# A change to a kernel

A Trainium2 kernel in raw Bass. Each change is traced through the code before it is run; then its result is given, and at the end why.

## The inputs

From the reference program:

~~~python
D_MODEL = 1024
BATCH = 1
SEQ = 512
DEPTH = 1
CHUNK = 64
D_MIX = D_MODEL
SSD_WIDTH = D_MIX // 2
ATTN_WIDTH = D_MIX - SSD_WIDTH
SSD_HEAD_DIM = 64
SSD_HEADS = SSD_WIDTH // SSD_HEAD_DIM
SSD_GROUPS = 2
SSD_HPG = SSD_HEADS // SSD_GROUPS
SSD_STATE = 128
SSD_CONV = 4
SSD_CHUNK = CHUNK
XBC_DIM = SSD_WIDTH + 2 * SSD_GROUPS * SSD_STATE
ATTN_HEAD_DIM = 64
ATTN_HEADS = ATTN_WIDTH // ATTN_HEAD_DIM
LEFT_CHUNKS = 8
BAND = (LEFT_CHUNKS + 1) * CHUNK
MAX_REL = 128
N_REL = 2 * MAX_REL + 1
FFN_DIM = 2816
FFN_CONV = 3
ADA_DIM = 6 * D_MODEL
IN_SIZES = (SSD_WIDTH, XBC_DIM, SSD_HEADS, ATTN_WIDTH, ATTN_WIDTH, ATTN_WIDTH)
IN_DIM = sum(IN_SIZES)
IN_SPLITS = [int(v) for v in np.cumsum(IN_SIZES)[:-1]]
EPS = 1e-6
N_HEADS_ATTN = 8
N_KV_HEADS = 2
HEAD_DIM_ATTN = 64
ATTN_GROUP = N_HEADS_ATTN // N_KV_HEADS
WINDOW = 128
ATTN_BLOCK = WINDOW
N_REL_BUCKETS = 32
REL_MAX_DISTANCE = 128
N_HEADS_MLSTM = 4
HEAD_DIM_MLSTM = 128
MLSTM_CHUNK = 64
CONV_WIDTH = 5
N_GROUPS = 4
def setup_inputs(seed=0):
    out = dict(first_inputs(seed))
    for name, value in second_inputs(seed + 1).items():
        if name != "x":
            out[name + "_2"] = value
    return out
def setup_inputs(seed=0):
    import zlib
    import numpy as np
    out = dict(_drawn_inputs(seed))
    spreads = {}
    factors = {'norm1_g_2': 2.852,
     'attn_q_gain_2': 8.0,
     'attn_k_gain_2': 8.0,
     'attn_sink_2': 8.0,
     'mlstm_conv_b_2': 62.773,
     'mlstm_out_gain_2': 24.881,
     'merge_b_2': 21.411,
     'b_router_expert_2': 15.778,
     'norm2_g_2': 8.0,
     'b_router_group_2': 6.636}
    for name, (base, spread) in spreads.items():
        noise = np.random.default_rng([zlib.crc32(name.encode()), seed]).standard_normal(out[name].shape)
        drawn = base * np.exp(spread * noise) if base else spread * noise
        out[name] = __import__('jax').numpy.asarray(drawn.astype(out[name].dtype))
    for name, factor in factors.items():
        out[name] = (out[name] * factor).astype(out[name].dtype)
    return out
~~~

## The kernel

This version passes the check below. Parts that the changes do not touch are left out, as marked.

~~~python
import math
from contextlib import ExitStack
import numpy as np
import concourse.bass as bass
from concourse import mybir
F32 = mybir.dt.float32
I32 = mybir.dt.int32
U32 = mybir.dt.uint32
ALU = mybir.AluOpType
ACT = mybir.ActivationFunctionType
AX = mybir.AxisListType.X
ds = bass.ds
P = 128
T = 512
NT = T // P
D = 1024
KD = D // P
EPS = 1e-6
NEG = -1e30
HEADS = 8
HD = 64
FFN = 2816
FT = FFN // P
MAX_REL = 128
Z0, XBC0, DT0, Q0, K0, V0 = 0, 512, 1536, 1544, 2056, 2568
QA0, KA0, QM0, KM0, VM0, OM0, GM0, MG0 = 0, 512, 768, 1280, 1792, 2304, 2816, 2832
WIN = 128
BUCKETS = 32
MH = 4
E = 32
EF = 512
CAP = 64
OVB = (2 * T) // CAP - 1
ROWS = 3072
assert ROWS >= (E + OVB) * CAP
COLS = {}
# ... lines 37 to 42 left out
NCOL = _at
ROWP = {}
# ... lines 45 to 49 left out
NROW = _at
# ... lines 51 to 63 left out
def two_blocks(nc, a, out, dbg=None, stop="end"):
    ctx = ExitStack()
    with ctx:
        def sb(name, shape, dt=F32):
            return ctx.enter_context(nc.sbuf_tensor(name, shape, dt))
        def sem(name):
            return ctx.enter_context(nc.semaphore(name))
        bank = [ctx.enter_context(nc.psum_tensor(f"bank{i}", [P, 512], F32)) for i in range(8)]
        SLOT = 4096
# ... lines 73 to 76 left out
        W = 16896
# ... lines 78 to 97 left out
        def view(base, at, *shape):
            n = int(np.prod(shape))
            v = base[:, at:at + n]
            if len(shape) == 1:
                return v
            if len(shape) == 2:
                return v.rearrange("p (a b) -> p a b", b=shape[1])
            return v.rearrange("p (a b c) -> p a b c", b=shape[1], c=shape[2])
        sm_at = [0]
        def sm(*shape):
            at = sm_at[0]
            sm_at[0] += int(np.prod(shape))
            assert sm_at[0] <= 960
            return view(small, at, *shape)
        def col(name, i=0, n=1):
            at, w = COLS[name]
            return cols[:, at + i:at + i + n]
        def row(name, i=0, n=None):
            at, w = ROWP[name]
            return rows[:, at + i:at + i + (w if n is None else n)]
# ... lines 118 to 124 left out
        T1 = view(arena, 4120, HEADS, 256)
# ... lines 126 to 135 left out
        H = view(arena, 14360, 512)
# ... lines 137 to 149 left out
        T2 = view(arena, 11824, HEADS, 384)
# ... lines 151 to 169 left out
        def slot(i, k, n):
            return ws[i][:, 0:k * n].rearrange("p (k n) -> p k n", n=n)
        dtr = sm(NT, 8)
        dtv = sm(NT, 8)
        adt = sm(NT, 8)
        acs = sm(NT, 8)
        nacs = sm(NT, 8)
        tot = sm(NT, 8)
        ea = sm(NT, 8)
        dte = sm(NT, 8)
        cd = sm(NT, 8)
        expa = sm(8)
        lp = [sm(64) for _ in range(4)]
        nmax = sm(3)
        asum = sm(3)
        arec = sm(3)
        esk = sm(3)
        ssq = sm(4)
        rsq = sm(4)
        gt = sm(NT, 16)
        lf = sm(NT, 8)
        Ft = sm(NT, 8)
        vt = sm(NT, 8)
        nM = sm(NT, 8)
        em = sm(NT, 8)
        dn = sm(4)
        gk = sm(2)
        eps = sm(1)
        one = sm(1)
        quad = sm(1)
        def scratch(name, shape):
            return nc.dram_tensor(name, shape, F32, kind="Internal").ap()
        ext1 = scratch("ext1", (8, 383))
        ext2 = scratch("ext2", (8, 512))
        skew1 = scratch("skew1", (P, HEADS, 383))
        skew2 = scratch("skew2", (P, HEADS, 512))
        xs_d = scratch("xs_d", (ROWS, D))
        ys_d = scratch("ys_d", (ROWS, D))
        names = """ld_cols ld_x ld_rows ld_small ld_tab ld_rel e1_rdy ext1_w ld_T1 ext2_w ld_T2
        consts zeroed t1_masked cact_rdy cwide_rdy ada_used ada_row ada_full mod_rdy h_part
        nsq nsum nvar nroot h_rdy
        dense_full act_free dve_free pads dt_full dt_raw
        s_full s_bias p_max p_exp p_norm pt_full pt_ev o_full o_ev
        conv_rdy conv_silu lx_rdy lx_exp alog_exp dta a_full a_rdy a_exp at_full at_rdy e2_rdy row_var row_root
        xs_full xs_ev b_full b_ev cb_full cb_rdy r_full seg_rdy seg_exp mt_rdy xd_rdy y_full y_rdy y_sq y_nrm yt_full yt_ev h_upd
        up_full up_first up_g up_silu up_free up_seq dn_full dn_free
        gt_full gt_rdy f_full vt_rdy vr_full scan_rdy mk_full m_rdy m_exp
        qsq qsum qvar qroot qn_rdy swapped ms_full dgm_rdy u_full wd_rdy w_exp w_rdy n_full hm_rdy hm_sq hm_fin hmt_full hmt_ev
        mg_full mg_sig mg_free u_rdy
        xk_full xk_ev xk_sq htok_rdy xg_rdy lg_full lg_rdy lg_exp top_rdy oh_rdy rank_full slots_rdy tab_rdy scattered
        ld_xs xt_full xt_ev g_full uu_full sil_rdy he_rdy yy_full yy_ev y_st
        ht_full ht_ev ov_w ov_xs ov_st stored comb out_st
        vseq pseq """.split()
        S = {n: sem(n) for n in names}
        landed = [sem(f"landed{i}") for i in range(6)]
        gath = [sem(f"gathered{t}") for t in range(NT)]
        owners, home = [], []
        def groups(n, who, banks=(0, 1, 2, 3)):
            first = len(owners)
            owners.extend(who[i % len(who)] for i in range(n))
            home.extend(banks[(first + i) % len(banks)] for i in range(n))
            return first
        G_XBC = groups(8, "AV")
        G_Z = groups(4, "A", (2, 3))
        G_V = groups(4, "A", (2, 3))
        G_K = groups(4, "A", (2, 3))
        G_Q = groups(4, "A", (2, 3))
        G_WS = groups(8, "V", (0, 1))
        G_WA = groups(8, "V")
        G_QA = groups(4, "AV")
        G_KA = groups(1, "A")
        G_VA = groups(1, "V")
        G_QM = groups(8, "AV")
        G_VM = groups(4, "AV")
        G_OM = groups(4, "A")
        G_WO2 = groups(8, "V")
        def emptied(g):
            who = owners[g]
            return (S["act_free"] if who == "A" else S["dve_free"]), owners[:g + 1].count(who)
        loads = [0] * 6
        ATT1 = [(h, q, 0, q + 1) for h in range(HEADS) for q in range(NT)]
        ATT2 = [(h, q, max(q - 1, 0), min(q + 1, NT - 1) - max(q - 1, 0) + 1) for h in range(HEADS) for q in range(NT)]
        NI = len(ATT1)
        R = {}
# ... lines 254 to 272 left out
        QBANK = (4, 6, 7, 4, 6)
# ... lines 274 to 286 left out
        def src_of(g):
            b = bank[home[g]][:, :]
            return b.rearrange("p (h d) -> p h d", d=P) if G_VM <= g < G_VM + 4 else b
# ... lines 290 to 292 left out
        def on(st):
            return stages.index(st) <= last
        def slab(w, n):
            return w[n * P:(n + 1) * P, :]
# ... lines 297 to 300 left out
            def load(tag, i, src, after=None):
                if after is not None:
                    sp.wait_ge(*after)
                sp.dma_start(ws[i][:, 0:src.shape[1]], src).then_inc(landed[i], 16)
                loads[i] += 1
                arrived[tag] = (landed[i], 16 * loads[i])
            def dense(g):
                return (S["dense_full"], g)
# ... lines 309 to 314 left out
                def ada(j, i, n):
                    load(("ada", j), i, slab(a["w_ada"], j), (S["ada_used"], n))
# ... lines 317 to 337 left out
                def up(n, i, after):
                    load(("up", i), i, slab(wu, n), after)
# ... lines 340 to 379 left out
                def gate_of(e):
                    return wg[ds(e * P, P), :]
                def up_of(e):
                    return wu[ds(e * P, P), :]
                def down_of(e):
                    return wd[ds(e * P, P), :]
# ... lines 386 to 418 left out
        def _(pe):
            def full_k(bk, lhs, rhs, n_k=KD, sl=None):
                dst = bank[bk][:, :] if sl is None else sl
                for k in range(n_k):
                    ins = pe.matmul(dst, lhs(k), rhs(k), start=(k == 0), stop=(k == n_k - 1))
                return ins
            def come(tag):
                pe.wait_ge(*arrived[tag])
            def free(g):
                before = [i for i in range(g) if home[i] == home[g]]
                if before:
                    pe.wait_ge(*emptied(before[-1]))
            def feature(g, w, c0, src=None, parts=None):
                src = hT if src is None else src
                free(g)
                for k in range(KD):
                    if parts is not None:
                        pe.wait_ge(S["h_part"], parts + k + 1)
                    ins = pe.matmul(bank[home[g]][:, :], w[:, k, c0:c0 + P], src[:, k, :], start=(k == 0), stop=(k == KD - 1))
                ins.then_inc(S["dense_full"], 1)
            def token(g, w, t):
                free(g)
                full_k(home[g], lambda k: hT[:, k, t * P:(t + 1) * P], lambda k: w[:, k, :]).then_inc(S["dense_full"], 1)
            def ada_rows(j):
                come(("ada", j))
                if j == 0:
                    pe.wait_ge(S["cwide_rdy"], 1)
                if j >= 2:
                    pe.wait_ge(S["ada_row"], j - 1)
                bk = 4 + j % 2
                w = slot(ada_slot[j], KD, 512)
                for k in range(KD):
                    g = slice(32 * (k % 4), 32 * (k % 4) + 32)
                    ins = pe.matmul(bank[bk][g, :], cwide[:, k, :], w[:, k, :], start=(k < 4), stop=(k >= 4))
                ins.then_inc(S["ada_used"], 1)
            def ada_cols(j):
                pe.wait_ge(S["ada_row"], j + 1)
                acc_ = arow[:, j % 2, :]
                for c in range(4):
                    m = 4 * j + c
                    ins = pe.matmul(bank[7][:, m:m + 1], acc_[:, c * P:(c + 1) * P], quad, start=True, stop=True)
                ins.then_inc(S["ada_full"], 1)
            def norm_sums(n):
                pe.wait_ge(S["nsq"], n + 1)
                full_k(0, lambda k: ones[:, :], lambda k: hT[:, k, :], sl=bank[6][:, :]).then_inc(S["nsum"], 1)
            def attention(items, first, q_of, k_of, v_of, nblk, pT, between=None):
                def scores(i):
                    h, q, k0, n = items[i]
                    x = first + i
                    if x >= 2:
                        pe.wait_ge(S["s_bias"], x - 1)
                    pe.matmul(bank[4 + x % 2][:, 0:n * P], q_of(h, q), k_of(h, k0, n), start=True, stop=True)\
                      .then_inc(S["s_full"], 1)
                def turn(i):
                    h, q, k0, n = items[i]
                    x = first + i
                    pe.wait_ge(S["p_norm"], x + 1)
                    if x >= 2:
                        pe.wait_ge(S["pt_ev"], x - 1)
                    for b in range(n):
                        ins = pe.transpose(bank[6 + x % 2][:, b * P:(b + 1) * P], nblk[:, x % 3, b * P:(b + 1) * P],
                                           ident[:, :])
                    ins.then_inc(S["pt_full"], 1)
                def values(i):
                    h, q, k0, n = items[i]
                    x = first + i
                    pe.wait_ge(S["pt_ev"], x + 1)
                    if i % 8 == 0 and x >= 16:
                        pe.wait_ge(S["o_ev"], x // 8 - 1)
                    po = HD * (h % 2)
                    dst = bank[2 + (x // 8) % 2][po:po + HD, q * P:(q + 1) * P]
                    for b in range(n):
                        ins = pe.matmul(dst, v_of(h, k0 + b), pT[:, x % 2, b * P:(b + 1) * P], start=(b == 0), stop=(b == n - 1))
                    ins.then_inc(S["o_full"], 1)
                scores(0)
                scores(1)
                for i in range(NI):
                    if i + 2 < NI:
                        scores(i + 2)
                    turn(i)
                    if i >= 1:
                        values(i - 1)
                    if between:
                        between(i)
                values(NI - 1)
# ... lines 504 to 511 left out
                def xbc(c):
                    if c % 4 == 0:
                        come(f"xbc{c // 4}")
                    feature(G_XBC + c, slot(3 * (c // 4), KD, 512), (c % 4) * P, parts=0 if c == 0 else None)
# ... lines 516 to 569 left out
                def fill(n):
                    for _ in range(n):
                        next(more)
                def sums():
                    pe.wait_ge(S["dta"], 1)
                    pe.wait_ge(S["dt_raw"], 1)
                    pe.matmul(bank[6][:, 0:32], tri[:, :], adt.rearrange("p t e -> p (t e)"), start=True, stop=True)
                    pe.matmul(bank[6][:, 32:64], ones[:, :], adt.rearrange("p t e -> p (t e)"), start=True, stop=True)\
                      .then_inc(S["a_full"], 1)
                    pe.wait_ge(S["ada_row"], 11)
                    for t in range(NT):
                        ins = pe.matmul(bank[4][0:HEADS, t * P:(t + 1) * P], adt[:, t, :], tri[:, :], start=True, stop=True)
                    ins.then_inc(S["at_full"], 1)
# ... lines 583 to 610 left out
                def decays(c):
                    if c == 0:
                        pe.wait_ge(S["at_rdy"], 1)
                        pe.wait_ge(S["ada_row"], 12)
                    else:
                        pe.wait_ge(S["seg_rdy"], c)
                    for e in range(HEADS):
                        ins = pe.matmul(bank[4 + e // 4][:, (e % 4) * P:(e % 4 + 1) * P],
                                        ident[0:HEADS, e:e + 1].to_broadcast([HEADS, P]), acsT[:, c * P:(c + 1) * P],
                                        start=True, stop=True)
                    ins.then_inc(S["r_full"], 1)
                def states(c):
                    pe.wait_ge(S["xd_rdy"], c + 1)
                    if c == 0:
                        pe.wait_ge(S["cb_rdy"], 2)
                    else:
                        pe.wait_ge(S["h_upd"], c)
                    for g in range(2):
                        gs = slice(g * 256, (g + 1) * 256)
                        pe.matmul(bank[7][:, gs], Btok[:, c, g * P:(g + 1) * P], xde2[c % 2][:, gs], start=True, stop=True)
# ... lines 631 to 643 left out
                def turn_y(c):
                    pe.wait_ge(S["y_nrm"], c + 1)
                    if c >= 1:
                        pe.wait_ge(S["yt_ev"], c)
                    for f in range(4):
                        ins = pe.transpose(bank[1][:, f * P:(f + 1) * P], y[:, f * P:(f + 1) * P], ident[:, :])
                    ins.then_inc(S["yt_full"], 1)
# ... lines 651 to 685 left out
                def out_ssd(i):
                    m, k = i // 4, i % 4
                    if i == 0:
                        pe.wait_ge(S["yt_ev"], NT)
                        come("wo0")
                        come("wo1")
                    if k == 0:
                        free(G_WS + m)
                    ins = pe.matmul(bank[home[G_WS + m]][:, :], wo[m // 4][:, k, (m % 4) * P:(m % 4 + 1) * P], yT[:, k, :],
                                    start=(k == 0), stop=(k == 3))
                    if k == 3:
                        ins.then_inc(S["dense_full"], 1)
# ... lines 698 to 702 left out
            if on("wout"):
                for m in range(KD):
                    free(G_WA + m)
                    for k in range(4, KD):
                        if m == 0:
                            pe.wait_ge(S["o_ev"], k - 3)
                        if m in (2, 3):
                            pe.wait_ge(S["o_ev"], 4)
                        ins = pe.matmul(bank[home[G_WA + m]][:, :], wo[m // 4][:, k, (m % 4) * P:(m % 4 + 1) * P],
                                        yT[:, k, :], start=(k == 4), stop=(k == KD - 1))
# ... lines 713 to 716 left out
                def up_slab(j, landed_at, reuse):
                    pe.wait_ge(landed[j], landed_at)
                    w = slot(j, KD, 512)
                    for c in range(4):
                        if reuse is not None:
                            pe.wait_ge(S["up_free"], reuse + (c + 1))
                        half = (c % 2) * 256 + (c // 2) * P
                        full_k(4 * j + c, lambda k: w[:, k, half:half + P], lambda k: hT[:, k, :]).then_inc(S["up_full"], 1)
# ... lines 725 to 735 left out
                def down_tile(j, landed_at, reuse):
                    pe.wait_ge(landed[2 + j], landed_at)
                    if reuse is not None:
                        pe.wait_ge(S["dn_free"], reuse)
                    w = slot(2 + j, FT, P)
                    full_k(j, lambda k: w[:, k, :], lambda k: actT[:, k, :], n_k=FT).then_inc(S["dn_full"], 1)
# ... lines 742 to 751 left out
            if on("proj2"):
# ... lines 753 to 763 left out
                for i, tag in enumerate(("qm", "km")):
# ... lines 765 to 769 left out
                    for n in ((0, 1, 2), (3, 4))[i]:
                        if n >= 3:
                            pe.wait_ge(S["qvar"], n - 2)
                        pe.matmul(bank[QBANK[n]][:, :], block1[:, :], sq2[:, n, :], start=True, stop=True).then_inc(S["qsum"], 1)
                for i, (tag, g0) in enumerate((("vm", G_VM), ("om", G_OM))):
                    come(tag)
# ... lines 776 to 787 left out
                def k2(h, k0, n):
                    po, kv = HD * (h % 2), h // 4
                    src = qaT[:, 4, :] if kv == h % 2 else kaS
                    return src[po:po + HD, k0 * P:(k0 + n) * P]
# ... lines 792 to 794 left out
            if on("mlstm"):
                pe.wait_ge(S["dta"], 2)
                pe.wait_ge(S["o_ev"], 8)
                for t in range(NT):
                    for d in range(2):
# ... lines 800 to 819 left out
                def spread(x):
                    pe.wait_ge(S["dgm_rdy"], x + 1)
                    if x >= 2:
                        pe.wait_ge(S["w_exp"], 4 * (x - 1))
                    pe.matmul(bank[x % 2][:, :], ones[:, :], dgm[:, :, :], start=True, stop=True).then_inc(S["u_full"], 1)
                def turn_head(h):
                    pe.wait_ge(S["hm_fin"], h + 1)
                    for half in range(2):
                        if h or half:
                            pe.wait_ge(S["hmt_ev"], 2 * h + half)
                        for i in range(2):
                            ins = pe.transpose(bank[2 + i][:, 258:258 + P], hm[:, 2 * half + i, :], ident[:, :])
                        ins.then_inc(S["hmt_full"], 1)
                spread(0)
                for x in range(2 * MH):
                    h, d = x // 2, x % 2
                    if d == 0:
                        if h >= 1:
                            pe.wait_ge(S["w_rdy"], 8 * h)
                        for j in range(NT):
                            pe.matmul(bank[4 + j][:, :], mconv[:, 4 + h, j * P:(j + 1) * P], mconv[:, h, :],
                                      start=True, stop=True).then_inc(S["ms_full"], 1)
                    if x + 1 < 2 * MH:
                        spread(x + 1)
# ... lines 844 to 906 left out
            if on("end"):
                base = [arrived[(n, b)][1] for b in range(2) for n in ("eg", "eu", "ed")]
                def both_k(n_k, lhs, rhs, dst):
                    for k in range(n_k):
                        for b in range(2):
                            ins = pe.matmul(dst[b * CAP:(b + 1) * CAP, :], lhs(b, k), rhs(b, k), start=(k == 0),
                                            stop=(k == n_k - 1))
                    return ins
                def turn_rows():
                    for x in range(2):
                        for f in range(4):
                            ins = pe.transpose(bank[x][:, f * P:(f + 1) * P], xsr[:, (4 * x + f) * P:(4 * x + f + 1) * P],
                                               ident[:, :])
                        ins.then_inc(S["xt_full"], 1)
                def turn_inner():
                    for f in range(4):
                        ins = pe.transpose(bank[4][:, f * P:(f + 1) * P], hE[:, f * P:(f + 1) * P], ident[:, :])
                    ins.then_inc(S["ht_full"], 1)
                def pair(p, first, last):
                    pe.wait_ge(S["xt_ev"], p * 2 + 2)
                    for half, full in enumerate(("g_full", "uu_full")):
# ... lines 928 to 972 left out
        def bmid(v, n):
            return v.unsqueeze(1).to_broadcast([v.shape[0], n, v.shape[1]])
        def blast(v, n):
            return v.unsqueeze(len(v.shape)).to_broadcast(list(v.shape) + [n])
        @block.vector
        def _(ve):
            done = {n: 0 for n in S}
            def tell(ins, name):
                ins.then_inc(S[name], 1)
                done[name] += 1
                return done[name]
            def own(name):
                ve.wait_ge(S[name], done[name])
            def seq(ins):
                tell(ins, "vseq")
                own("vseq")
            def empty(g):
                dst, f = dest[g]
                ve.wait_ge(S["dense_full"], g + 1)
                if f == 1.0:
                    ins = ve.tensor_copy(dst, src_of(g))
                else:
                    ins = ve.tensor_scalar(dst, src_of(g), f, None, ALU.mult)
                tell(ins, "dve_free")
            def empties(g0, n):
                for g in range(g0, g0 + n):
                    if owners[g] == "V":
                        empty(g)
            def norm_var(n):
                ve.wait_ge(S["nsum"], n + 1)
                tell(ve.tensor_scalar(rs, bank[6][:, :], 1.0 / D, EPS, ALU.mult, ALU.add), "nvar")
# ... lines 1004 to 1030 left out
            def conv(src, dst, f, taps, name, n_f):
                seq(ve.tensor_scalar(dst[:, f, :], src[:, f, 0:T], col(name, f), None, ALU.mult))
                for j in range(1, taps):
                    ins = ve.scalar_tensor_tensor(dst[:, f, :], src[:, f, j:j + T], col(name, j * n_f + f), dst[:, f, :],
                                                  ALU.mult, ALU.add)
                    if j < taps - 1:
                        seq(ins)
                tell(ins, "conv_rdy")
            def empties_conv(g0, *args, after={}):
                for f in range(KD):
                    if owners[g0 + f] == "V":
                        empty(g0 + f)
                        own("dve_free")
                    else:
                        ve.wait_ge(*emptied(g0 + f))
                    conv(args[0], args[1], f, *args[2:])
                    if f in after:
                        after[f]()
            def attention(items, first, bias, P_, out_of, sink, between=None):
                def masked_max(i):
                    h, q, k0, n = items[i]
                    x = first + i
                    ve.wait_ge(S["s_full"], x + 1)
                    if x >= 3:
                        ve.wait_ge(S["pt_full"], x - 2)
                    sc, p = bank[4 + x % 2], P_[:, x % 3, :]
                    tell(bias(h, q, n, sc, p), "s_bias")
                    own("s_bias")
                    m = nmax[:, x % 3:x % 3 + 1]
                    if sink:
                        seq(ve.tensor_reduce(m, p[:, 0:n * P], AX, ALU.max))
                        tell(ve.tensor_scalar(m, m, row("sink", h, 1), -1.0, ALU.max, ALU.mult), "p_max")
                    else:
                        tell(ve.tensor_reduce(m, p[:, 0:n * P], AX, ALU.max, negate=True), "p_max")
                def normalize(i):
                    h, q, k0, n = items[i]
                    x = first + i
                    b = slice(x % 3, x % 3 + 1)
                    ve.wait_ge(S["p_exp"], x + 1)
                    if sink:
                        seq(ve.tensor_tensor(asum[:, b], asum[:, b], esk[:, b], ALU.add))
                    seq(ve.reciprocal(arec[:, b], asum[:, b]))
                    tell(ve.tensor_scalar(P_[:, x % 3, 0:n * P], P_[:, x % 3, 0:n * P], arec[:, b], None, ALU.mult), "p_norm")
                def take(j):
                    ve.wait_ge(S["o_full"], first + 8 * j + 8)
                    tell(ve.tensor_copy(out_of(j), bank[2 + (first // 8 + j) % 2][:, :]), "o_ev")
                masked_max(0)
                for i in range(NI):
                    if i + 1 < NI:
                        masked_max(i + 1)
                    normalize(i)
                    if i % 8 == 3 and i > 8:
                        take(i // 8 - 1)
                    if between:
                        between(i)
                take(NI // 8 - 1)
            ve.wait_ge(S["consts"], 1)
            ve.tensor_reduce(quad, ident[:, ::32], AX, ALU.add)
            ve.wait_ge(S["cact_rdy"], 1)
            tell(ve.tensor_copy(cwide, blast(cact[:, :], 32)), "cwide_rdy")
            def ada_taken(j):
                ve.wait_ge(S["ada_used"], j + 1)
                if j >= 2:
                    ve.wait_ge(S["ada_full"], j - 1)
                tell(ve.tensor_copy(arow[:, j % 2, :], bank[4 + j % 2][:, :]), "ada_row")
# ... lines 1096 to 1125 left out
            if on("ssd"):
# ... lines 1127 to 1156 left out
                def heads(v):
                    return v.rearrange("p (e d) -> p e d", d=HD)
                def inputs(c):
                    if c >= 2:
                        ve.wait_ge(S["y_full"], c - 1)
                    seq(ve.tensor_tensor(heads(xdt2[c % 2]), heads(xstok[:, c, :]), blast(dtv[:, c, :], HD), ALU.mult))
                    tell(ve.tensor_tensor(heads(xde2[c % 2]), heads(xdt2[c % 2]), blast(dte[:, c, :], HD), ALU.mult), "xd_rdy")
                def exponents(c):
                    ve.wait_ge(S["r_full"], c + 1)
                    for e in range(HEADS):
                        ins = ve.tensor_scalar(Mt2[c % 2][:, e, :], bank[4 + e // 4][:, (e % 4) * P:(e % 4 + 1) * P],
                                               nacs[:, c, e:e + 1], 0.0, ALU.add, ALU.min)
                    tell(ins, "seg_rdy")
                def y_turned(c):
                    ve.wait_ge(S["yt_full"], c + 1)
                    tell(ve.tensor_tensor(yT[:, 0:4, c * P:(c + 1) * P], bank[1][:, :].rearrange("p (f t) -> p f t", t=P),
                                          blast(col("ssd_norm", 0, 4), P), ALU.mult), "yt_ev")
                inputs(0)
                exponents(0)
                for c in range(NT):
# ... lines 1177 to 1179 left out
                    tell(ve.tensor_tensor(Mt[:, 4:8, :], Mt[:, 4:8, :], bmid(CBm[:, c, 1, :], 4), ALU.mult), "mt_rdy")
                    own("mt_rdy")
                    if c + 1 < NT:
                        inputs(c + 1)
                    if c >= 1:
                        y_turned(c - 1)
                    if c + 1 < NT:
                        exponents(c + 1)
                    seq(ve.tensor_tensor(heads(y2), heads(xstok[:, c, :]), blast(row("d_skip"), HD), ALU.mult))
                    ve.wait_ge(S["y_full"], c + 1)
                    if c == 0:
                        tell(ve.tensor_copy(H, bank[7][:, :]), "h_upd")
                    else:
                        seq(ve.tensor_tensor(heads(H), heads(H), blast(cd[:, c, :], HD), ALU.mult))
                        tell(ve.tensor_tensor(H, H, bank[7][:, :], ALU.add), "h_upd")
                        own("h_upd")
                    seq(ve.tensor_tensor(y2, y2, bank[0][:, :], ALU.add))
                    if c >= 1:
                        seq(ve.tensor_tensor(heads(y), heads(bank[6][:, :]), blast(ea[:, c, :], HD), ALU.mult))
                        seq(ve.tensor_tensor(y2, y, y2, ALU.add))
                    own("h_upd")
                    tell(ve.tensor_tensor(y, y2, ztok[:, c, :], ALU.mult), "y_rdy")
                    ve.wait_ge(S["y_sq"], c + 1)
                    tell(ve.tensor_scalar(rsq[:, 0:1], ssq[:, 0:1], 1.0 / 512, EPS, ALU.mult, ALU.add), "row_var")
                    ve.wait_ge(S["row_root"], c + 1)
                    seq(ve.reciprocal(rsq[:, 0:1], rsq[:, 0:1]))
                    tell(ve.tensor_scalar(y, y, rsq[:, 0:1], None, ALU.mult), "y_nrm")
                y_turned(NT - 1)
            if on("att"):
                ve.wait_ge(S["t1_masked"], 1)
                own("mod_rdy")
                def bias1(h, q, n, sc, p):
                    if q == 0:
                        return ve.tensor_tensor(p[:, 0:P], sc[:, 0:P], T1[:, h, P:2 * P], ALU.add)
                    far = (q - 1) * P
                    if far:
                        ve.tensor_scalar(p[:, 0:far], sc[:, 0:far], row("rel_far", h, 1), None, ALU.add)
                    return ve.tensor_tensor(p[:, far:far + 2 * P], sc[:, far:far + 2 * P], T1[:, h, :], ALU.add)
                def added(m):
                    ve.wait_ge(S["dense_full"], G_WS + m + 1)
                    tell(ve.scalar_tensor_tensor(xT[:, m, :], bank[home[G_WS + m]][:, :], mod[:, 16 + m:17 + m],
                                                 xT[:, m, :], ALU.mult, ALU.add), "dve_free")
                def out_ssd(i):
                    if i % 4 == 1 and i >= 5:
                        added(i // 4 - 1)
                attention(ATT1, 0, bias1, pr, lambda j: yT[:, 4 + j, :], False, between=out_ssd)
                added(KD - 1)
                own("dve_free")
            if on("wout"):
                own("mod_rdy")
                for m in range(KD):
                    ve.wait_ge(S["dense_full"], G_WA + m + 1)
                    tell(ve.scalar_tensor_tensor(xT[:, m, :], bank[home[G_WA + m]][:, :], mod[:, 16 + m:17 + m],
                                                 xT[:, m, :], ALU.mult, ALU.add), "dve_free")
            if on("ffn"):
                own("dve_free")
                seq(ve.scalar_tensor_tensor(aff[:, :], mod[:, 32:40], 1.0, col("norm_ffn", 0, 8), ALU.add, ALU.mult))
                norm(1, aff, mod[:, 24:32], hT)
                def scal(name, i):
                    return cols[:, ds(i + COLS[name][0], 1)] if not isinstance(i, int) else col(name, i)
# ... lines 1240 to 1267 left out
            if on("norm2"):
                ve.tensor_scalar(mnf, tri[:, :], -NEG, NEG, ALU.mult, ALU.add)
                seq(ve.tensor_scalar(mnb, trib[:, :], -NEG, NEG, ALU.mult, ALU.add))
                norm(2, col("final_norm", 0, 8), None, xT)
                norm(3, col("norm1", 0, 8), None, hT)
            if on("proj2"):
# ... lines 1274 to 1277 left out
                def q_variances(lo, hi):
                    for i in range(lo, hi):
                        ve.wait_ge(S["qsum"], i + 1)
                        tell(ve.tensor_scalar(sq2[:, i, :], bank[QBANK[i]][:, :], 1.0 / HD, EPS, ALU.mult, ALU.add), "qvar")
                def q_normed(i):
                    ve.wait_ge(S["qroot"], i + 1)
                    seq(ve.reciprocal(sq2[:, i, :], sq2[:, i, :]))
                    gain = gk[:, 1:2] if i == 4 else gk[:, 0:1]
                    tell(ve.scalar_tensor_tensor(qaT[:, i, :], qaT[:, i, :], gain, sq2[:, i, :], ALU.mult, ALU.mult), "qn_rdy")
                empties_conv(G_QM, mraw, mconv, 5, "ml_cw", 8, after={4: lambda: q_variances(0, 3)})
                q_variances(3, 5)
                own("dve_free")
                q_normed(0)
                q_normed(1)
                for t in range(NT):
                    if owners[G_VM + t] == "V":
                        empty(G_VM + t)
                        if t < NT - 1:
                            q_normed(2)
                            q_normed(3)
                q_normed(4)
                ve.wait_ge(S["gt_full"], 1)
                tell(ve.tensor_tensor(gt, bank[5][:, 0:64].rearrange("p (t e) -> p t e", e=16), bmid(row("gate_b"), NT), ALU.add),
                     "gt_rdy")
            if on("att2"):
                own("dve_free")
                own("conv_rdy")
                ve.wait_ge(S["ld_T2"], 16)
                def bias2(h, q, n, sc, p):
                    j0 = P if q == 0 else 0
                    return ve.tensor_tensor(p[:, 0:n * P], sc[:, 0:n * P], T2[:, h, j0:j0 + n * P], ALU.add)
                attention(ATT2, NI, bias2, pr2, lambda j: yaT[:, j, :], True)
            if on("mlstm"):
                flat = lambda v: v.rearrange("p t e -> p (t e)")
                g5 = gt.rearrange("p t (d k h) -> p t d k h", d=2, k=2)
                fx, ix = lp[3][:, 32:64], lp[2][:, 32:64]
                own("gt_rdy")
                for t in range(NT):
                    ve.tensor_copy(fx[:, t * 8:t * 8 + 8].rearrange("p (d h) -> p d h", d=2), g5[:, t, :, 1, :])
                    ins = ve.tensor_copy(ix[:, t * 8:t * 8 + 8].rearrange("p (d h) -> p d h", d=2), g5[:, t, :, 0, :])
                seq(ins)
                l = log1p_exp(fx, 32)
                tell(ve.scalar_tensor_tensor(flat(lf), fx, 0.0, l, ALU.min, ALU.subtract), "dta")
                ve.wait_ge(S["f_full"], 1)
                seq(ve.tensor_copy(flat(Ft), bank[0][:, 0:32]))
                tell(ve.tensor_tensor(flat(vt), ix, flat(Ft), ALU.subtract), "vt_rdy")
                ve.wait_ge(S["vr_full"], 1)
                for d in range(2):
                    seq(ve.tensor_copy(rowv[0:4, d, :], bank[1 + d][0:4, :]))
                    r = rowv[0:4, d, :] if d == 0 else rowv[0:4, d, ::-1]
                    tell(ve.tensor_tensor_scan(r, r, r, 0.0, ALU.max, ALU.max), "scan_rdy")
                ve.wait_ge(S["mk_full"], 1)
                seq(ve.tensor_scalar(flat(nM), bank[3][:, 0:32], -1.0, None, ALU.mult))
                tell(ve.tensor_tensor(flat(em), flat(Ft), flat(nM), ALU.subtract), "m_rdy")
                ve.wait_ge(S["m_exp"], 1)
                def diagonals(x):
                    ci = 4 * (x % 2) + x // 2
                    if x >= 1:
                        ve.wait_ge(S["u_full"], x)
                    tell(ve.tensor_tensor(dgm, bmid(ident[:, :], NT),
                                          nM[:, :, ci:ci + 1].to_broadcast([P, NT, P]), ALU.mult), "dgm_rdy")
                def masked(x):
                    d, ci = x % 2, 4 * (x % 2) + x // 2
                    ve.wait_ge(S["u_full"], x + 1)
                    if x >= 2:
                        ve.wait_ge(S["n_full"], x - 1)
                    for j in range(NT):
                        b = slice(j * P, (j + 1) * P)
                        tell(ve.scalar_tensor_tensor(Wm2[d][:, j, b], bank[d][:, b], vt[:, j, ci:ci + 1],
                                                     mnf if d == 0 else mnb, ALU.add, ALU.add), "wd_rdy")
# ... lines 1348 to 1431 left out
                    ins = ve.tensor_tensor(R["em"][:, t, :].rearrange("p (g e) -> p g e", e=8),
                                           R["lg"][:, t, 4:36].rearrange("p (g e) -> p g e", e=8),
                                           blast(R["g1"][:, t, :], 8), ALU.add)
# ... lines 1435 to 1479 left out
            if on("end"):
                n2 = col("norm2", 0, 8)
                def rows_turned(p):
                    for x in range(2):
                        ve.wait_ge(S["xt_full"], p * 2 + (x + 1))
                        ve.tensor_tensor(xsT[:, 4 * x:4 * x + 4, :], bank[x][:, :].rearrange("p (f t) -> p f t", t=P),
                                         blast(n2[:, 4 * x:4 * x + 4], P), ALU.mult).then_inc(S["xt_ev"], 1)
                def pair(p, first, last):
                    ve.wait_ge(S["sil_rdy"], p + 1)
                    ve.wait_ge(S["uu_full"], p + 1)
                    if not first:
                        ve.wait_ge(S["ht_full"], p)
                    ve.tensor_tensor(hE, sg, bank[3][:, :], ALU.mult).then_inc(S["he_rdy"], 1)
                    if not last:
                        rows_turned(p + 1)
# ... lines 1495 to 1519 left out
        def _(ac):
            done = {n: 0 for n in S}
            def act(dst, src, f, name=None, **kw):
                ins = nc.scalar.activation(dst, src, f, **kw)
                if name:
                    ins.then_inc(S[name], 1)
                    done[name] += 1
            def own(name):
                ac.wait_ge(S[name], done[name])
            def empty(g, f=ACT.Copy):
                dst, fac = dest[g]
                ac.wait_ge(S["dense_full"], g + 1)
                act(dst, src_of(g), f, "act_free", scale=fac)
            def empties(g0, n):
                for g in range(g0, g0 + n):
                    if owners[g] == "A":
                        empty(g)
            def norm(n):
                act(hT[:, :, :], xT[:, :, :], ACT.Square, "nsq")
                ac.wait_ge(S["nvar"], n + 1)
                act(rs, rs, ACT.Sqrt, "nroot")
            def attention(items, first, P_, PT_, sink, between=None):
                def exps(i):
                    h, q, k0, n = items[i]
                    x = first + i
                    b = slice(x % 3, x % 3 + 1)
                    ac.wait_ge(S["p_max"], x + 1)
                    if sink:
                        act(esk[:, b], row("sink", h, 1), ACT.Exp, bias=nmax[:, b])
                    act(P_[:, x % 3, 0:n * P], P_[:, x % 3, 0:n * P], ACT.Exp, "p_exp", bias=nmax[:, b], accum_out=asum[:, b])
                def turned(i):
                    h, q, k0, n = items[i]
                    x = first + i
                    ac.wait_ge(S["pt_full"], x + 1)
                    if x >= 2:
                        ac.wait_ge(S["o_full"], x - 1)
                    act(PT_[:, x % 2, 0:n * P], bank[6 + x % 2][:, 0:n * P], ACT.Copy, "pt_ev")
                exps(0)
                for i in range(NI):
                    if i + 1 < NI:
                        exps(i + 1)
                    turned(i)
                    if between:
                        between(i)
            ac.dma_start(rows[:, :], a["rows"].partition_broadcast(P)).then_inc(S["ld_rows"], 16)
# ... lines 1565 to 1573 left out
            ac.wait_ge(S["ld_rel"], 16)
            act(e1[:, 0:127], e1[:, 127:128].to_broadcast([HEADS, 127]), ACT.Copy, "e1_rdy")
            own("e1_rdy")
            ac.dma_start(ext1, e1).then_inc(S["ext1_w"], 16)
            ac.wait_ge(S["ext1_w"], 16)
            ac.dma_start(skew1, ext1.unsqueeze(0).to_broadcast([P, HEADS, 383])).then_inc(S["ext1_w"], 16)
            ac.wait_ge(S["ld_rows"], 16)
            act(expa, row("a_log"), ACT.Exp, "alog_exp")
            ac.wait_ge(S["e2_rdy"], 1)
            ac.dma_start(ext2[:, :], e2[0:8, :]).then_inc(S["ext2_w"], 16)
            if on("proj"):
                def silu(f):
                    ac.wait_ge(S["conv_rdy"], f + 1)
                    act(xbcT[:, f, :], xbcT[:, f, :], ACT.Silu, "conv_silu", bias=col("ssd_cb", f))
                def ada_taken(j):
                    ac.wait_ge(S["ada_used"], j + 1)
                    ac.wait_ge(S["ada_full"], j - 1)
                    act(arow[:, j % 2, :], bank[4 + j % 2][:, :], ACT.Copy, "ada_row")
# ... lines 1592 to 1609 left out
                ac.wait_ge(S["ext2_w"], 16)
                ac.dma_start(skew2, ext2.unsqueeze(0).to_broadcast([P, HEADS, 512])).then_inc(S["ext2_w"], 16)
            if on("ssd"):
                ac.wait_ge(S["lx_rdy"], 1)
# ... lines 1614 to 1618 left out
                def rows_in(t):
                    ac.wait_ge(S["xs_full"], t + 1)
                    act(xstok[:, t, :], bank[1][:, :], ACT.Copy, "xs_ev")
                def decay(c):
                    ac.wait_ge(S["seg_rdy"], c + 1)
                    act(Mt2[c % 2], Mt2[c % 2], ACT.Exp, "seg_exp")
                def root(c):
                    ac.wait_ge(S["y_rdy"], c + 1)
                    act(y2, y, ACT.Square, "y_sq", accum_out=ssq[:, 0:1])
                    ac.wait_ge(S["row_var"], c + 1)
                    act(rsq[:, 0:1], rsq[:, 0:1], ACT.Sqrt, "row_root")
# ... lines 1630 to 1664 left out
            if on("ffn"):
                ac.wait_ge(*emptied(G_WA + 7))
                norm(1)
                def slab(n, j):
                    for c in range(4):
                        tile = n * 2 + (c // 2 + (FT if c % 2 else 0))
                        w2 = col("ffn_cw", tile + 2 * (2 * FT)) if isinstance(n, int) else \
                            cols[:, ds(tile + (4 * FT + COLS["ffn_cw"][0]), 1)]
                        ac.wait_ge(S["up_full"], n * 4 + (c + 1))
                        if not isinstance(n, int) or n >= 2:
                            ac.wait_ge(S["up_g"], n * 2 + (c // 2 - 3))
                        nc.scalar.activation(acc[:, j, c, :], bank[4 * j + c][:, :], ACT.Copy, scale=w2).then_inc(S["up_first"], 1)
                        if c % 2:
                            ac.wait_ge(S["up_free"], n * 4 + c)
                            nc.scalar.activation(acc[:, j, c - 1, :], acc[:, j, c - 1, :], ACT.Silu).then_inc(S["up_silu"], 1)
# ... lines 1680 to 1690 left out
            if on("proj2"):
                ac.wait_ge(S["ext2_w"], 32)
                ac.wait_ge(S["dn_full"], 8)
                ac.dma_start(T2, bass.AP(tensor=skew2.tensor, offset=127, ap=[[HEADS * 512 - 1, P], [512, HEADS], [1, 384]])).then_inc(S["ld_T2"], 16)
                empties(G_QA, G_QM - G_QA)
                own("act_free")
                ac.wait_ge(*emptied(G_QA + 3))
                act(sq2, qaT, ACT.Square, "qsq")
                empties(G_QM, G_VM - G_QM)
                for i in range(5):
                    ac.wait_ge(S["qvar"], i + 1)
                    act(sq2[:, i, :], sq2[:, i, :], ACT.Sqrt, "qroot")
                empties(G_VM, G_OM - G_VM)
                for t in range(NT):
                    ac.wait_ge(S["dense_full"], G_OM + t + 1)
                    act(omtok[:, t, :], bank[home[G_OM + t]][:, :], ACT.Sigmoid, "act_free")
            if on("att2"):
                for f in range(KD):
                    ac.wait_ge(S["conv_rdy"], KD + f + 1)
                    act(mconv[:, f, :], mconv[:, f, :], ACT.Silu, "conv_silu", bias=col("ml_cb", f))
                attention(ATT2, NI, pr2, pr2T, True)
            if on("mlstm"):
                ac.wait_ge(S["lx_rdy"], 2)
                act(lp[0][:, 0:32], lp[0][:, 0:32], ACT.Exp, "lx_exp", scale=-1.0)
                ac.wait_ge(S["m_rdy"], 1)
                act(em, em, ACT.Exp, "m_exp", scale=-1.0)
                def exps(x):
                    h, d = x // 2, x % 2
                    ac.wait_ge(S["wd_rdy"], 4 * x + 4)
                    for j in range(NT):
                        b = slice(j * P, (j + 1) * P)
                        r = slice((j + 1) * P, T) if d == 0 else slice(0, j * P)
                        if r.start < r.stop:
                            act(Wm2[d][:, j, r], bank[d][:, r], ACT.Exp, bias=vt[:, j, 4 * d + h:4 * d + h + 1])
                        act(Wm2[d][:, j, b], Wm2[d][:, j, b], ACT.Exp, "w_exp")
                def turned(h):
                    for half in range(2):
                        ac.wait_ge(S["hmt_full"], 2 * h + half + 1)
                        for i in range(2):
                            t0 = (2 * half + i) * P
                            act(ymT[:, h, t0:t0 + P], bank[2 + i][:, 258:258 + P], ACT.Copy, "hmt_ev" if i else None)
                exps(0)
                for x in range(2 * MH):
# ... lines 1734 to 1738 left out
                    if d == 1:
                        ac.wait_ge(S["hm_rdy"], 2 * h + 2)
                        for t in range(NT):
                            act(junk[:, t, :], hm[:, t, :], ACT.Square, "hm_sq", accum_out=ssq[:, t:t + 1])
                        ac.wait_ge(S["row_var"], NT + h + 1)
                        act(rsq, rsq, ACT.Sqrt, "row_root")
                turned(MH - 1)
            if on("merge"):
                for m in range(KD):
                    for c in range(2):
# ... lines 1749 to 1751 left out
                        act(mg_s[:, m % 2, c, :], bank[(4 * m + c) % 8][:, :], ACT.Sigmoid, "mg_sig",
                            bias=col("merge_b", 8 * c + m))
            if on("route"):
                for t in range(NT):
# ... lines 1756 to 1763 left out
            if on("end"):
# ... lines 1765 to 1767 left out
                ac.dma_start(xsr, xs_d[P:2 * P, :]).then_inc(S["ld_xs"], 16)
                def pair(p, first, more):
                    ac.wait_ge(S["g_full"], p + 1)
                    if not first:
# ... lines 1772 to 1810 left out
        def _(po):
            def then(ins):
                ins.then_inc(S["pseq"], 1)
                steps[0] += 1
                po.wait_ge(S["pseq"], steps[0])
# ... lines 1816 to 1830 left out
            po.wait_ge(S["ld_T1"], 16)
            po.memset(T1[0:HD, :, 3 * HD:4 * HD], NEG).then_inc(S["t1_masked"], 1)
            po.wait_ge(S["consts"], 1)
            for i in range(4):
# ... lines 1835 to 1867 left out
def slabs(w, *cuts):
    out = []
    for cut in cuts:
        c = np.concatenate([w[:, c0:c0 + n] for c0, n in cut], axis=1)
        out.append(c.reshape(-1, P, c.shape[1]).transpose(1, 0, 2).reshape(P, -1))
    return np.concatenate(out, axis=0)
def even(w, n):
    return slabs(w, *([(c, n)] for c in range(0, w.shape[1], n)))
def per_expert(w):
    e, rows, n = w.shape
    return w.reshape(e, rows // P, P, n).transpose(0, 2, 1, 3).reshape(e * P, -1)
def columns(v, tiles):
    return np.asarray(v).reshape(-1, P).T
def kernel(**inp):
# ... lines 1882 to 1885 left out
    cvals = {
# ... lines 1887 to 1890 left out
        "norm2": one["norm2_g_2"], "q_gain": np.tile(one["attn_q_gain_2"], 2), "k_gain": np.tile(one["attn_k_gain_2"], 2),
# ... lines 1892 to 1923 left out
    aps = {k: nc.dram_tensor(f"in_{k}", v.shape, F32, kind="ExternalInput").ap() for k, v in arrays.items()}
    out = nc.dram_tensor("out", (T, D), F32, kind="ExternalOutput").ap()
# ... lines 1926 to 1929 left out
~~~

## The check

Each version is built for the chip and then run in the instruction-level simulator with its race detector on. The run must end, and the outputs must be finite and agree with the reference within bounds. A version can fail by a data race, a semaphore race, a deadlock, NaN or inf, wrong values, a read of memory that it has not written, or a refusal by the build. The simulator fills memory that was never written with NaN and refuses most reads of bytes that still belong to an earlier tile.

## Change 1, to the kernel above

~~~diff
--- before.py
+++ after.py
@@ -1713,7 +1713,7 @@
                 ac.wait_ge(S["lx_rdy"], 2)
                 act(lp[0][:, 0:32], lp[0][:, 0:32], ACT.Exp, "lx_exp", scale=-1.0)
                 ac.wait_ge(S["m_rdy"], 1)
-                act(em, em, ACT.Exp, "m_exp", scale=-1.0)
+                act(em, em, ACT.Ln, "m_exp", scale=-1.0)
                 def exps(x):
                     h, d = x // 2, x % 2
                     ac.wait_ge(S["wd_rdy"], 4 * x + 4)
~~~

### Trace

1. The diff has one hunk, on the scalar engine in the mLSTM part: `act(em, em, ACT.Exp, "m_exp", scale=-1.0)` becomes `act(em, em, ACT.Ln, "m_exp", scale=-1.0)`. It touches `em`, an SBUF tile from `sm(NT, 8)`, 4×8 = 32 fp32 columns on 128 partitions, read and written in place. It touches semaphores `m_rdy` (wait) and `m_exp` (increment). No bank, shape or index changes.

2. Does the synchronisation still close? The producer is `tell(ve.tensor_tensor(flat(em), flat(Ft), flat(nM), ALU.subtract), "m_rdy")`; the scalar engine waits `ac.wait_ge(S["m_rdy"], 1)`, and the helper still attaches `ins.then_inc(S[name], 1)` because the name argument is kept. The vector engine's `ve.wait_ge(S["m_exp"], 1)` is met by the same single increment as before. The instruction before it on this engine writes `lp[0]`, other columns of `small`. No hang or race arises.

3. Is the operand form legal? Input and output are the same SBUF access pattern in fp32, the scale is an immediate, and the function is an enum member. The Trainium skill's page on ScalarE lists `Ln` among the functions of ACTIVATE, and says the back end places a table load before an activation that needs one. A build refusal is not indicated.

4. What argument reaches the logarithm? The log forget gate is `flat(lf), fx, 0.0, l, ALU.min, ALU.subtract`, that is min(f, 0) minus `l`. The body of `log1p_exp` is left out, but its name and this use give the log-sigmoid, which is at most 0. `Ft` is taken from `bank[0][:, 0:32]` after `f_full`; those matmul lines are left out, and the use fits a cumulative sum F of `lf`.

5. Next, `flat(vt), ix, flat(Ft), ALU.subtract` gives v = i − F. The scan `ve.tensor_tensor_scan(r, r, r, 0.0, ALU.max, ALU.max)` starts at 0.0, forward for d = 0 and on `::-1` for d = 1, so M at a token is max(0, all v seen so far, its own included). `flat(nM), bank[3][:, 0:32], -1.0` stores −M, on the reading that the left-out `mk` matmuls turn the scanned rows back into columns.

6. So `em` before the activation is F − (−M) = F + M. At the first token of a direction this is F0 + max(0, i0 − F0) = max(F0, i0). At a middle token t it is at least F_t + v_t = i_t, and at least F_t. At the last token the same bound holds. The activation multiplies by −1.0, so its argument is −(F + M), which is at most −i_t.

7. Can that argument be negative? It is at every entry where i_t > 0, and also wherever an earlier positive input gate still dominates after its decay. There are 512 tokens × 8 direction-head columns = 4096 entries. `i` is `bank[5][:, 0:64]` plus `row("gate_b")`, a projection plus bias. The listed `factors` do not scale a gate bias, and its drawing is not printed. Unless that bias lies far below zero, positive entries must occur among 4096 samples. The exponential accepted either sign; the real logarithm of a negative number is undefined, giving NaN.

8. Could a different stage hide this? `em` plays the part of the floor exp(−m) for the denominator `dn`; the lines using it are left out. A finite wrong floor could be partly concealed: the head output is squared into `ssq` and rooted by `act(rsq, rsq, ACT.Sqrt, "row_root")`, a per-token normalisation that cancels a common positive factor. That cancellation does not repair NaN, since a NaN denominator makes the whole row and its square sum NaN. A maximum that dropped NaN would hide it, but no printed line shows that, and the tile `em` itself would already hold NaN on the way.

9. What if every input gate were negative? Then −(F + M) > 0 and the logarithm is finite, e.g. m = −2 yields 0.69 where exp(2) = 7.39 is needed. The fault would then be in values, perhaps masked by the normalisation of step 8. That is the main residual uncertainty, together with the unseen bias.

10. Weighing: order, space and operands are sound. The first fault to be met is NaN in `em`, on every schedule, at entries with positive F + M, before the denominator is formed. Wrong finite values rank second. The forecast is a failure by NaN.

Verdict before the run: it produces NaN or inf (chance of passing: 6 in 100).

### Result

The version produced NaN or inf.

~~~text
NonfiniteError: dt.float32@small_set+764:[[960, 128], [1, 32]]_acted has 4042 nan elements, 98.681640625%
~~~

## Why change 1 failed

Another version passed the same check. Against the failing version (the hunks that bear on the fault; 6 others are left out):

~~~diff
--- before.py
+++ after.py
@@ -1713,7 +1712,7 @@
                 ac.wait_ge(S["lx_rdy"], 2)
                 act(lp[0][:, 0:32], lp[0][:, 0:32], ACT.Exp, "lx_exp", scale=-1.0)
                 ac.wait_ge(S["m_rdy"], 1)
-                act(em, em, ACT.Ln, "m_exp", scale=-1.0)
+                act(em, em, ACT.Exp, "m_exp", scale=-1.0)
                 def exps(x):
                     h, d = x // 2, x % 2
                     ac.wait_ge(S["wd_rdy"], 4 * x + 4)
~~~

The edited line `act(em, em, ACT.Ln, "m_exp", scale=-1.0)` takes the logarithm of −`em`. The message names the tile. Adding up the `sm` calls in order, `gt` starts at 572, `lf` at 636, `Ft` at 668, `vt` at 700, `nM` at 732 and `em` at 764, with 32 columns on 128 partitions, as in `small_set+764:[[960, 128], [1, 32]]_acted`.

`em` holds `Ft` − `nM`, likely the gate sum F plus the running maximum M, with `nM` as −M; the matmuls behind both are left out. Wherever that stabiliser is positive, the argument −(F + M) is negative and the real logarithm is undefined. The message counts 4042 of 128 × 32 = 4096 entries, 98.68%, so all but 54 give NaN.

The deciding rule is arithmetic: ACTIVATE computes func(scale · in + bias), as the Trainium skill's page on ScalarE states, and Exp accepts either sign while Ln does not.

The hunk shown restores `ACT.Exp` and cures it. A chip would be harmed too, since the code asks for the wrong function (not run).

The trace in hindsight. Step 7 decided it: positive stabilisers reach Ln with a negative argument. Step 7 left the gate bias open and step 9 the all-negative case with finite wrong values; 4042 NaN entries settle both, since positive values of F + M fill nearly the whole tile. Steps 4 and 5 rested on the left-out `log1p_exp` body and matmuls behind `f_full` and `mk_full`; step 8 rested on the left-out use of `em` and stays untested, because the message already stops at the activation output. The second fault ranked in step 10, wrong finite values, comes from the same line, and the passing version lacks it.

To carry over. When a change swaps the activation function in place, work out the sign range of scale · in + bias from the lines that produce the operand, and test it against the new function's domain.
